# A change to a kernel

A Trainium2 kernel in raw Bass. Each change is traced through the code before it is run; then its result is given, and at the end why.

## The inputs

From the reference program:

~~~python
D_MODEL = 1024
BATCH = 1
SEQ = 256
DEPTH = 2
N_MIXERS = 2
GRID_W = 64
S5_WIDTH = D_MODEL // 2
S5_GROUP = 16
S5_STATE = 64
S5_GROUPS = S5_WIDTH // S5_GROUP
DT_MIN = 1e-3
DT_MAX = 1e-1
N_HEADS = 16
HEAD_DIM = D_MODEL // N_HEADS
WIN_ROWS_MAX = 8
WIN_COLS = 16
Q_COL_BLOCK = 16
COL_BAND = Q_COL_BLOCK + WIN_COLS
N_COL_BLOCKS = GRID_W // Q_COL_BLOCK
N_GROUPS = 4
EXPERTS_PER_GROUP = 8
TOP_K_IN_GROUP = 2
EXPERT_FF = D_MODEL // 4
PLE_DIM = 256
N_S5_LAYERS = (DEPTH + 1) // 2
N_NAT_LAYERS = DEPTH // 2
RMS_EPS = 1e-6
MASK_VALUE = -1e30
kernel_name = "hybrid_s5_natten_hmoe_encoder"
~~~

The reference program's inputs, by name, type and shape:

~~~text
x: float32 [1, 256, 1024]
p: float32 [2, 1, 256, 256]
norm_mix: float32 [2, 1024]
norm_ffn: float32 [2, 1024]
norm_ple: float32 [2, 1024]
s5_w_in: float32 [1, 1024, 512]
s5_lam_re: float32 [1, 2, 32, 64]
s5_lam_im: float32 [1, 2, 32, 64]
s5_log_dt: float32 [1, 2, 32]
s5_b_re: float32 [1, 2, 32, 64, 16]
s5_b_im: float32 [1, 2, 32, 64, 16]
s5_c_re: float32 [1, 2, 32, 16, 64]
s5_c_im: float32 [1, 2, 32, 16, 64]
s5_d: float32 [1, 512]
s5_w_out: float32 [1, 512, 2048]
nat_w_qkv: float32 [1, 1024, 3072]
nat_q_norm: float32 [1, 64]
nat_k_norm: float32 [1, 64]
nat_rpb: float32 [1, 16, 15, 31]
nat_w_o: float32 [1, 1024, 1024]
moe_w_group: float32 [2, 1024, 4]
moe_b_group: float32 [2, 4]
moe_w_expert: float32 [2, 1024, 32]
moe_b_expert: float32 [2, 32]
moe_w_gate: float32 [2, 4, 8, 1024, 256]
moe_w_up: float32 [2, 4, 8, 1024, 256]
moe_w_down: float32 [2, 4, 8, 256, 1024]
ple_w_proj: float32 [2, 256, 1024]
ple_w_gate: float32 [2, 1024, 1024]
~~~

## The kernel

This version passes the check below. Parts that the changes do not touch are left out, as marked.

~~~python
import math
from contextlib import ExitStack
import concourse.bass as bass
from concourse import mybir
F32 = mybir.dt.float32
F32R = mybir.dt.float32r
U32 = mybir.dt.uint32
I32 = mybir.dt.int32
ALU = mybir.AluOpType
ACT = mybir.ActivationFunctionType
AX = mybir.AxisListType
P = 128
D = 1024
T = 256
TT = T // P
KD = D // P
EPS = 1e-6
SG, SH, SP_ = 32, 16, 64
SW = SG * SH
L = 8
NC_ = T // L
NH, HD, GW, ROWS = 16, 64, 64, 4
WR, WC = 8, 16
MASKV = -1e30
NG, EG = 4, 8
NE = NG * EG
FF = 256
CAP = 64
GE = 4
GS = GE * CAP
NQ = NE // GE
NP = NE // 2
# ... lines 33 to 36 left out
def bc(ap, axis, n):
    dims = [list(d) for d in ap.ap]
    dims.insert(axis, [0, n])
    return bass.AP(ap.tensor, ap.offset, dims)
def program(nc, I, out):
    ctx = ExitStack()
    with ctx:
        sems = {}
        def S(name):
            if name not in sems:
                sems[name] = ctx.enter_context(nc.semaphore(name))
            return sems[name]
        base = 16512
        addr = [base]
        def at(name, shape, dtype, off):
            return nc.alloc_sbuf_tensor_at(name, shape, dtype, offset=off)
        def new(name, shape, dtype=F32):
            n = 4
            for s in shape[1:]:
                n *= s
            n = (n + 31) // 32 * 32
            t = at(name, shape, dtype, addr[0])
            addr[0] += n
            return t
        ident = new("ident", [P, P])
# ... lines 62 to 103 stand in the diff
        ring = [at(f"ring{s}", [P, RS], F32, A_R + s * RS * 4) for s in range(4)]
        ring += [at(f"ring{4 + s}", [P, RS], F32, A_XG + 16384 + s * RS * 4) for s in range(2)]
        S_OV = 5
        PS = ctx.enter_context(nc.psum_tensor("PS", [P, 8, 512], F32))
        rpbr = nc.dram_tensor("rpbr", (NH * (2 * WR - 1), 2 * WC - 1), F32, kind="Internal").ap()
# ... lines 109 to 115 left out
        IT = {}
# ... lines 117 to 162 left out
        for i in range(2):
            for e in range(NE):
                s_ = items[moe_item[i] + e][0]
                cnt_[s_] = cnt_.get(s_, 0) + 1
                nth_moe[moe_item[i] + e] = cnt_[s_]
        def arrived(eng, n):
            eng.wait_ge(loaded[items[n][0]], 48 * nth[n])
        def down_arrived(eng, n):
# ... lines 171 to 190 stand in the diff
                 I["norm_mix"][1], I["norm_ffn"][1], I["norm_ple"][1]]
        def gain_of(n):
            if n % 3 == 2:
                return gain_hi, S("gain_hi_loaded"), 16 * (n // 3 + 1)
            return gain_s, S("gain_s_loaded"), 16 * (n // 3 * 2 + n % 3 + 1)
        O1 = A_R + RS * 4
        A_T = A_R + 2 * RS * 4
        s5W = at("s5W", [P, 2, SG, L, SH], F32, A_XG)
# ... lines 199 to 206 left out
        braw = at("braw", [P, SP_, SH], F32, A_H + 8192)
# ... lines 208 to 222 left out
        wp_i = at("wp_i", [P, L], I32, O1 + 3232)
        wp = at("wp", [P, L], F32, O1 + 3264)
        cidx_i = at("cidx_i", [P, NC_], I32, O1 + 3296)
        cidx = at("cidx", [P, NC_], F32, O1 + 3424)
        t32 = at("t32", [P, 3, SG], F32, O1 + 3552)
        quarter = at("quarter", [P, 1], F32, O1 + 3936)
        zrow = at("zrow", [1, P], F32, A_S + 5632)
        pw = at("pw", [P, 7, SG, L], F32, O1 + 4096)
        sc = [at(f"sc{n}", [P, SG, NC_], F32, a_) for n, a_ in
              enumerate((A_R + 16384, A_R + 20480, A_O, A_O + 4096, A_H + 12288, O1 + 20480))]
# ... lines 233 to 267 stand in the diff
        qss = at("qss", [P, TT, 2 * NH], F32, A_W)
        qms = at("qms", [P, TT, 2 * NH], F32, A_W + 256)
        qrs = at("qrs", [P, TT, 2 * NH], F32, A_W + 512)
        qkw = at("qkw", [P, 2], F32, A_W + 1024)
        qT = at("qT", [P, NH // 2, T], F32, A_XG + 16384)
        kT = at("kT", [P, NH // 2, T], F32, A_XG + 24576)
        oT = at("oT", [P, NH // 2, T], F32, A_O)
        bias = [at("bias_a", [P, NH // 2, TT, ROWS, GW], F32, A_H),
                at("bias_b", [P, NH // 2, TT, ROWS, GW], F32, A_HI)]
        prob = at("prob", [P, 4, TT, T], F32, A_XG)
        probT = at("probT", [P, 2, 2, T], F32, A_XG + 8192)
# ... lines 279 to 292 left out
        pT = at("pT", [P, 2, T], F32, A_H)
        sg = [at(f"sg{n}", [P, 512], F32, A_H + 2048 + 2048 * n) for n in range(2)]
        pr = [at(f"pr{n}", [P, 512], F32, A_H + 6144 + 2048 * n) for n in range(2)]
        oh_ov = at("oh_ov", [P, TT, CAP], F32, A_S)
        xo = at("xo", [P, KD, CAP], F32, A_XG)
        selTo = at("selTo", [CAP, T], F32, A_XG + 2048)
        oo = at("oo", [CAP, D], F32, A_XG + 4096)
        slu = at("slu", [CAP, FF], F32, A_XG + 8192)
# ... lines 301 to 308 stand in the diff
            with eng.If(eng.value_load(many[0:1, 0:1], min_val=0, max_val=2 * T) > 0):
                if first:
                    first()
                with eng.Fori(0, NOV) as n:
                    body(n)
# ... lines 314 to 316 left out
        def load_router(eng, i):
            eng.dma_start(wr[:, :, 0:NG], kp(I["moe_w_group"][i], KD)).then_inc(S("router_loaded"), 16)
            eng.dma_start(wr[:, :, NG:], kp(I["moe_w_expert"][i], KD)).then_inc(S("router_loaded"), 16)
            eng.dma_start(rbias[:, 0:NG], bc(I["moe_b_group"][i], 0, P)).then_inc(S("router_loaded"), 16)
            eng.dma_start(rbias[:, NG:], bc(I["moe_b_expert"][i], 0, P)).then_inc(S("router_loaded"), 16)
        def seq(eng, sem):
            n = [0]
            def link(ins):
                n[0] += 1
                ins.then_inc(sem, 1)
                eng.wait_ge(sem, n[0])
# ... lines 328 to 330 left out
        def _(sp):
# ... lines 332 to 360 left out
            sp.dma_start(gain_s[:, :], bc(gains[0], 0, P)).then_inc(S("gain_s_loaded"), 16)
# ... lines 362 to 377 left out
            sp.dma_start(gain_s[:, :], bc(gains[1], 0, P)).then_inc(S("gain_s_loaded"), 16)
# ... lines 379 to 384 left out
            for i in range(2):
# ... lines 386 to 407 left out
                sp.wait_ge(S("d_done"), 2 * NP * (i + 1))
# ... lines 409 to 420 left out
        def _(pool):
# ... lines 422 to 424 left out
            pool.memset(tri[:, :], 1.0)
            pool.memset(ones[:, :], 1.0)
            link(pool.memset(negh[:, :], 0.0))
            pool.affine_select(out=ident[:, :], in_=ident[:, :], compare_op=ALU.not_equal, fill=1.0, base=0,
                               pattern=[[-1, P]], channel_multiplier=1).then_inc(S("ident_ready"), 1)
            pool.affine_select(out=tri[:, :], in_=tri[:, :], compare_op=ALU.is_gt, fill=0.0, base=0,
                               pattern=[[1, P]], channel_multiplier=-1)
            link(pool.affine_select(out=mask[:, :], in_=mask[:, :], compare_op=ALU.is_ge, fill=0.0,
                                    base=SH - 1, pattern=[[SH, L], [0, SH]], channel_multiplier=-1))
            link(pool.iota(wp_i[0:64, :], pattern=[[-1, L]], base=L - 1, channel_multiplier=0))
# ... lines 435 to 445 stand in the diff
                                        pattern=[[1, GW - WC]], channel_multiplier=-1))
                link(pool.affine_select(out=negh[b:b + 64, WC:GW], in_=negh[b:b + 64, WC:GW],
                                        compare_op=ALU.is_ge, fill=MASKV, base=WC // 2 - 1 - WC,
                                        pattern=[[-1, GW - WC]], channel_multiplier=1))
            link(pool.memset(quarter[:, :], TURN / 4))
# ... lines 451 to 480 left out
            for n in range(SG // 4):
                pool.wait_ge(S("T1_raw"), n + 1)
                tb = s5T[1][:, 4 * n:4 * n + 4, :]
                pool.affine_select(out=tb, in_=tb, compare_op=ALU.is_ge, fill=0.0, base=0,
                                   pattern=[[0, 4], [-SH, L], [0, SH]], channel_multiplier=1)\
# ... lines 486 to 498 left out
            for part in range(2):
# ... lines 500 to 513 left out
                for hh in range(hp):
                    b = bias[part][:, hh].rearrange("p a r c -> p (a r) c")
                    pool.tensor_tensor(b, b, bc(negh[:, ::-1], 1, TT * ROWS), ALU.add).then_inc(S("bias_ready"), 1)
# ... lines 517 to 524 left out
        def _(ac):
            link = seq(ac, S("act_own"))
            def load_gain(n):
                dst, sem, _ = gain_of(n)
                ac.dma_start(dst[:, :], bc(gains[n], 0, P)).then_inc(sem, 16)
# ... lines 530 to 537 left out
            def split_evict(n):
                for t, sem in enumerate(("h_T", "h_T2")):
                    for kq in range(2):
                        ac.wait_ge(S(sem), 2 * n + kq + 1)
                        ac.activation(hTh[:, 4 * kq:4 * kq + 4, P * t:P * t + P],
                                      PS[:, NB + 2 * t + kq, :].rearrange("p (k t) -> p k t", k=4),
                                      ACT.Copy).then_inc(S("hTh_ready"), 1)
            def dense_hi(n):
                q = 4 * dense.index(n)
                arrived(ac, n)
                for c in range(4):
                    if q + c >= 4:
                        ac.wait_ge(S("split_done"), q + c - 3)
                    ac.activation(dwh[:, c], dense_w(n, c)[0], ACT.Copy).then_inc(S("dense_hi"), 1)
            def norm_evict(n, dst):
                for kq in range(2):
                    ac.wait_ge(S("h_T"), 2 * n + kq + 1)
                    ac.activation(dst[:, 4 * kq:4 * kq + 4, 0:P], PS[:, NB + kq, :].rearrange("p (k t) -> p k t", k=4),
                                  ACT.Copy).then_inc(S("hT_a"), 1)
# ... lines 557 to 572 left out
            ac.activation(dec[:, :, :], bc(t32[:, 2], 2, NC_), ACT.Copy).then_inc(S("dec_ready"), 1)
# ... lines 574 to 605 left out
            for n in range(SG // 4):
                ac.wait_ge(S("T_done"), 2 * n + 2)
                ac.activation(s5T[1][:, 4 * n:4 * n + 4, :].rearrange("p g n -> p (g n)"),
                              PS[:, 2 * (n % 2) + 1, :], ACT.Copy).then_inc(S("T1_raw"), 1)
            def y_evict(k):
                ac.wait_ge(S("y_done"), k + 1)
                ac.activation(ys[:, :, 4 * k:4 * k + 4, :].rearrange("c s g h -> c g s h"),
                              PS[:, 6 + k, :].rearrange("c (g s h) -> c g s h", g=4, s=L),
                              ACT.Copy).then_inc(S("ys_part"), 1)
# ... lines 615 to 629 left out
            gelu_sq(3)
            gelu_tanh(2)
            gelu_tanh(3)
            for n in range(4):
                ac.wait_ge(S("glu_done"), n + 1)
# ... lines 635 to 648 stand in the diff
                    .then_inc(S("silu_ready"), 1)
            def out_hi(i, p):
                for n in range(2):
                    ac.wait_ge(S("d_done"), 2 * (NP * i + p) + n + 1)
                    if n == 0 and NP * i + p:
                        ac.wait_ge(S("comb_done"), NP * i + p)
                    ac.activation(ohi[:, 512 * n:512 * n + 512], PS[:, 2 + n, :], ACT.Copy)\
                        .then_inc(S("ohi_ready"), 1)
            def moe(i):
                norm_sq(1 + 3 * i)
                norm_evict(1 + 3 * i, hT)
                for t in range(TT):
                    ac.wait_ge(S("h_ready"), TT * (1 + 3 * i) + t + 1)
                    ac.activation(hhi[:, t], h[:, t, :].rearrange("p (a k) -> p k a", k=KD), ACT.Copy)\
                        .then_inc(S("hhi_ready"), 1)
                ac.wait_ge(S("top_ready"), i + 1)
                for t in range(TT):
# ... lines 666 to 684 stand in the diff
                def more(n):
                    name = lambda what: S(f"ov_{what}{i}")
                    ac.wait_ge(name("tensor"), n * 4 + 2)
                    ac.activation(slu[:, :], PS[0:CAP, 2, 0:FF], ACT.Silu).then_inc(name("silu"), 1)
                overflow(ac, i, more)
            def ple(i):
                ac.wait_ge(S("p_T"), i + 1)
                ac.activation(pT[:, :, :].rearrange("p k t -> p (k t)"), PS[:, 0, :], ACT.Copy).then_inc(S("pT_ready"), 1)
# ... lines 693 to 715 left out
            for w in range(7):
                if w < 6:
                    dense_hi(IT["qkv"][w])
                if w:
# ... lines 720 to 723 left out
                    ac.activation(dst, PS[:, 2 * (v_ % 2), :], ACT.Copy).then_inc(S("qkv_a"), 1)
# ... lines 725 to 755 left out
        def _(ve):
            link = seq(ve, S("dve_own"))
            tt = ve.tensor_tensor
            ts = ve.tensor_scalar
            stt = ve.scalar_tensor_tensor
            def norm_scale(n):
                ve.wait_ge(S("ss_ready"), TT * (n + 1))
                ts(ms[:, 0:TT], ss[:, 0:TT], 1.0 / D, EPS, ALU.mult, ALU.add).then_inc(S("ms_ready"), 1)
# ... lines 764 to 788 left out
            ve.tensor_copy(ldtb[:, :, :], bc(ldt[:, :], 2, SP_)).then_inc(S("ldt_wide"), 1)
# ... lines 790 to 803 left out
            ts(v[4], v[4], math.pi / 2, None, ALU.add).then_inc(S("ang_ready"), 1)
# ... lines 805 to 812 left out
            ts(pw[:, 2], pw[:, 2], 0.25, None, ALU.add).then_inc(S("phase_ready"), 1)
            ve.wait_ge(S("ss_ready"), TT)
            ts(ms[:, 0:TT], ss[:, 0:TT], 1.0 / D, EPS, ALU.mult, ALU.add).then_inc(S("ms_ready"), 1)
# ... lines 816 to 869 left out
            def mask_T(n):
                ve.wait_ge(S("T_done"), 2 * n + 1)
                tt(s5T[0][:, 4 * n:4 * n + 4, :], PS[:, 2 * (n % 2), :].rearrange("p (g n) -> p g n", g=4),
                   bc(mask[:, :], 1, 4), ALU.mult).then_inc(S("T0_ready"), 1)
# ... lines 874 to 904 left out
            stt(ta, qi, -1.0, S_, ALU.mult, ALU.mult).then_inc(S("S_ready"), 1)
# ... lines 906 to 945 left out
            def route(i):
# ... lines 947 to 960 left out
                for t in range(TT):
                    link(ve.tensor_reduce(ch[:, t, :], eo[:, t, :].rearrange("p (g e) -> p e g", g=NG), AX.X, ALU.add))
                for t in range(TT):
                    link(ve.max(emx[:, t, :], ch[:, t, :]))
                    link(ve.max_index(eix[:, t, :], emx[:, t, :], ch[:, t, :]))
                for j in range(2):
                    link(ve.tensor_copy(ef[:, j, :], eix[:, :, j]))
                    link(stt(eid[:, j, :], gf[:, :], float(EG), ef[:, j, :], ALU.mult, ALU.add))
                link(ts(ngm[:, :], gmx[:, :, 0], -1.0, None, ALU.mult))
                tt(dlt[:, :], emx[:, :, 1], emx[:, :, 0], ALU.subtract).then_inc(S("top_ready"), 1)
                for j in range(2):
                    for t in range(TT):
# ... lines 973 to 983 stand in the diff
                    link(tt(v2[:, :, :] if r < T // CAP - 1 else slot[:, :, :], v2[:, :, :], dst, ALU.add))
                link(ts(qoff[:, :], iota_e[:, 0:NQ], -float(GS), None, ALU.mult))
                link(tt(slotq[:, :, :, :], bc(slot[:, :, :], 1, NQ), bc(bc(qoff[:, :], 2, 2), 3, TT), ALU.add))
                ve.tensor_reduce(past[:, :], pr1[:, :, :], AX.XY, ALU.add).then_inc(S("past_ready"), 1)
                ve.wait_ge(S("past_ready"), i + 1)
            def token_weights(i):
                ve.wait_ge(S("gex_ready"), i + 1)
                link(stt(den[:, :], e21[:, :], 1.0, gsum[:, :], ALU.add, ALU.mult))
                link(ve.reciprocal(wgt[:, 0, :], den[:, :]))
                link(tt(wgt[:, 1, :], e21[:, :], wgt[:, 0, :], ALU.mult))
                for t in range(TT):
                    link(ts(wtok[:, t, :], eq[:, 0, t, :], wgt[:, 0, t:t + 1], None, ALU.mult))
                    ins = stt(wtok[:, t, :], eq[:, 1, t, :], wgt[:, 1, t:t + 1], wtok[:, t, :], ALU.mult, ALU.add)
                    ins.then_inc(S("wtok_ready"), 1)
                ve.wait_ge(S("wtok_ready"), TT * (i + 1))
            def select(i, q):
                n = NQ * i + q
# ... lines 1001 to 1013 stand in the diff
                    ve.wait_ge(S("st0_written"), i + 1)
                    ve.tensor_copy(wslot[:, 0, :], PS[:, 6, 0:2]).then_inc(S("st0_ready"), 1)
                else:
                    ve.wait_ge(S("m_written"), MIX[i, "W", q] + 1)
                    ve.tensor_copy(wslot[:, q % 2, :], PS[:, 1, 0:2]).then_inc(S("m_evicted"), 1)
                    ve.wait_ge(S("m_evicted"), MIX[i, "W", q] + 1)
# ... lines 1020 to 1025 stand in the diff
                    ve.wait_ge(S("m_written"), MIX[i, "S", q] + 1)
                    ve.tensor_copy(dst, PS[:, 1, :]).then_inc(S("m_evicted"), 1)
            def actT_evict(i, p):
                ve.wait_ge(S("m_written"), MIX[i, "T", p] + 1)
                if NP * i + p:
                    ve.wait_ge(S("d_done"), 2 * (NP * i + p))
                ve.tensor_copy(actT[:, :, :].rearrange("p k s -> p (k s)"), PS[:, 1, 0:2 * P])\
                    .then_inc(S("m_evicted"), 1)
            def gate(i, p):
                ve.wait_ge(S("silu_ready"), NP * i + p + 1)
                stt(act[:, p % 2], act[:, p % 2], wslot[:, p // 2 % 2, p % 2:p % 2 + 1],
                    PS[:, 0, FF:2 * FF].rearrange("p (f k) -> p k f", k=2), ALU.mult, ALU.mult)\
                    .then_inc(S("act_ready"), 1)
            def out_lo(i, p):
                for n in range(2):
                    ve.wait_ge(S("ohi_ready"), 2 * (NP * i + p) + n + 1)
# ... lines 1042 to 1044 left out
            def moe(i):
# ... lines 1046 to 1058 left out
                ts(many[:, :], PS[0:1, 4, 0:1], 1.0, None, ALU.min).then_inc(S("many_ready"), 1)
                select(i, 1)
                for p in range(NP):
                    q, o_ = divmod(p, 2)
# ... lines 1063 to 1076 left out
                ve.wait_ge(S("comb_done"), NP * (i + 1))
# ... lines 1078 to 1083 left out
                def more(n):
                    name = lambda what: S(f"ov_{what}{i}")
                    for j in range(2):
                        for t in range(TT):
# ... lines 1088 to 1090 left out
                            else:
                                stt(oh_ov[:, t, :], iota_slot[:, 0:CAP], slot[:, 1, t:t + 1], oh_ov[:, t, :],
                                    ALU.is_equal, ALU.add).then_inc(name("vector"), 1)
                        ve.wait_ge(name("vector"), n * 10 + 2 * j + 2)
                    ts(slot[:, :, :], slot[:, :, :], -float(CAP), None, ALU.add).then_inc(name("vector"), 1)
# ... lines 1096 to 1099 left out
                    ve.tensor_copy(wso[:, :], PS[0:CAP, 1, T:T + 1]).then_inc(name("vector"), 1)
# ... lines 1101 to 1108 left out
                    ve.tensor_copy(oo[:, :].rearrange("p (b n) -> p b n", b=2), PS[0:CAP, 0:2, :]).then_inc(name("vector"), 1)
# ... lines 1110 to 1151 left out
            for t in range(TT):
                ve.wait_ge(S("sq_ready"), t + 1)
                ve.tensor_reduce(qss[:, t, :], sq[:, :, :], AX.X, ALU.add).then_inc(S("qss_ready"), 1)
                ve.wait_ge(S("qss_ready"), t + 1)
                ts(qms[:, t, :], qss[:, t, :], 1.0 / HD, EPS, ALU.mult, ALU.add).then_inc(S("qms_ready"), 1)
            qkv_evict(5)
            for t in range(TT):
                ve.wait_ge(S("qrs_ready"), t + 1)
                tt(qk[:, t], qk[:, t], bc(qrs[:, t, :], 2, HD), ALU.mult).then_inc(S("qkn_ready"), 1)
# ... lines 1161 to 1166 left out
            def scores(a):
# ... lines 1168 to 1177 left out
                ve.tensor_reduce(mx[:, b, :], prob[:, b], AX.X, ALU.max, negate=True).then_inc(S("mx_ready"), 1)
# ... lines 1179 to 1206 left out
        def _(pe):
            mm = pe.matmul
# ... lines 1209 to 1221 left out
            def dense_mm(n, b0):
                q = 4 * dense.index(n)
                for c in range(4):
                    pe.wait_ge(S("dense_lo"), q + c + 1)
                    for k in range(2):
                        for t in range(TT):
                            r = slice(P * t, P * t + P)
                            lo = dense_w(n, c)[1][:, k, :]
                            for w, (a_, b_) in enumerate(((hTh, lo), (hTl, dwh[:, c, k, :]), (hTh, dwh[:, c, k, :]))):
                                ins = mm(PS[:, b0 + t, :], a_[:, 2 * c + k, r], b_, start=(c, k, w) == (0, 0, 0),
                                         stop=(c, k, w) == (3, 1, 2))
                    ins.then_inc(S("split_done"), 1)
            pe.wait_ge(S("ident_ready"), 1)
            pe.wait_ge(S("lam_loaded"), 48)
            for c in range(2):
                pe.transpose(PS[:, 4, SG * c:SG * c + SG], lam[:, c].rearrange("g d p -> g (d p)"), ident[0:SG, 0:SG])
# ... lines 1238 to 1249 stand in the diff
            w_in = ring[0][:, 0:KD * SW].rearrange("p (k n) -> p k n", k=KD)
            for a in range(4):
                for k in range(KD):
                    ins = mm(PS[:, 4 + a // 2, T * (a % 2):T * (a % 2) + T], w_in[:, k, P * a:P * a + P],
                             s5hT[:, k, :], start=k == 0, stop=k == KD - 1)
            ins.then_inc(S("u_done"), 1)
            pe.wait_ge(S("c_loaded"), 64)
            for c in range(2):
                for a in range(4):
                    ins = pe.transpose(PS[:, 6 + c, P * a:P * a + P],
                                       craw[:, c, a].rearrange("p d n -> p (d n)"), ident[:, :])
                ins.then_inc(S("c_T"), 1)
            def weights_T(n):
# ... lines 1263 to 1265 left out
                for gg in range(2):
                    for c in range(2):
                        o_ = 256 * gg + 128 * c
# ... lines 1269 to 1358 left out
            for n in range(4):
                t, c = divmod(n, 2)
                if n >= 2:
                    pe.wait_ge(S("glu_used"), n - 1)
                for k in range(4):
                    if n == 0:
                        pe.wait_ge(S("gelu_ready"), k + 1)
                    for w in range(2):
                        wv = ring[w][:, 0:4 * D].rearrange("p (k n) -> p k n", k=4)
# ... lines 1368 to 1388 stand in the diff
                    pe.wait_ge(S("m_evicted"), MIX[i, "W", q])
                for o_ in range(2):
                    for t in range(TT):
                        for h_ in range(2):
                            c = P * o_ + CAP * h_
                            e = GE * q + 2 * o_ + h_
                            ins = mm(PS[CAP * h_:CAP * h_ + CAP, b, o_:o_ + 1], sel[:, t, c:c + CAP].bitcast(F32),
                                     wtok[:, t, e:e + 1], start=t == 0, stop=t == 1)
                if q:
                    ins.then_inc(S("m_written"), 1)
            def sel_transposes(i, q):
                b = 7 if q == 0 else 1
                if q:
                    pe.wait_ge(S("m_evicted"), MIX[i, "S", q])
                for o_ in range(2):
                    for t in range(TT):
                        ins = pe.transpose(PS[:, b, T * o_ + P * t:T * o_ + P * t + P],
                                           sel[:, t, P * o_:P * o_ + P].bitcast(F32), ident[:, :])
                ins.then_inc(S("st0_written") if q == 0 else S("m_written"), 1)
            def gate_up(i, p, k0, k1):
                n = NP * i + p
                q, o_ = divmod(p, 2)
                wv = []
                for h_ in range(2):
                    it = moe_item[i] + 2 * p + h_
# ... lines 1414 to 1428 stand in the diff
                pe.wait_ge(S("act_ready"), NP * i + p + 1)
                pe.wait_ge(S("m_evicted"), MIX[i, "T", p])
                for k in range(2):
                    ins = pe.transpose(PS[:, 1, P * k:P * k + P], act[:, p % 2, k, :], ident[:, :])
                ins.then_inc(S("m_written"), 1)
            def down(i, p, n):
                wd = []
                for h_ in range(2):
                    it = moe_item[i] + 2 * p + h_
# ... lines 1438 to 1440 left out
                if n == 0:
                    pe.wait_ge(S("m_evicted"), MIX[i, "T", p] + 1)
                    if NP * i + p:
                        pe.wait_ge(S("olo_ready"), 2 * (NP * i + p))
# ... lines 1445 to 1449 left out
            def combine(i, p):
                q, o_ = divmod(p, 2)
                if q == 0:
                    pe.wait_ge(S("st0_ready"), 2 * (i + 1))
                else:
                    pe.wait_ge(S("m_evicted"), MIX[i, "S", q] + 1)
                for n in range(2):
                    pe.wait_ge(S("olo_ready"), 2 * (NP * i + p) + n + 1)
                    for t in range(TT):
                        for w, o_half in enumerate((ohi, olo)):
                            ins = mm(PS[:, 4 + 2 * t + n, :], selT[:, q % 2, o_, P * t:P * t + P],
                                     o_half[:, 512 * n:512 * n + 512], start=(p, w) == (0, 0),
                                     stop=(p, w) == (NP - 1, 1))
                ins.then_inc(S("comb_done"), 1)
            def moe(i):
                norm_T(1 + 3 * i)
                pe.wait_ge(S("router_loaded"), 64 * (i + 1))
                for t in range(TT):
                    for k in range(KD):
                        ins = mm(PS[:, 0, (NG + NE) * t:(NG + NE) * (t + 1)], hT[:, k, P * t:P * t + P], wr[:, k, :],
                                 start=k == 0, stop=k == KD - 1)
                ins.then_inc(S("logits_done"), 1)
# ... lines 1472 to 1482 stand in the diff
                mm(PS[0:1, 4, 0:1], past[:, :], ones[:, 0:1], start=True, stop=True).then_inc(S("past_done"), 1)
# ... lines 1484 to 1493 stand in the diff
                        combine(i, p - 2)
                    if p:
                        down(i, p - 1, 0)
                    if more_:
                        if o_:
                            sel_transposes(i, q + 1)
                        else:
# ... lines 1501 to 1508 stand in the diff
                down(i, NP - 1, 1)
                combine(i, NP - 1)
                def more(n):
# ... lines 1512 to 1521 stand in the diff
                        ins = mm(PS[0:CAP, 1, T:T + 1], oh_ov[:, t, :], wtok[:, t, bass.ds(n % NE, 1)],
                                 start=t == 0, stop=t == 1)
                    ins.then_inc(name("tensor"), 1)
                    s = S_OV
                    pe.wait_ge(S(f"ov_loaded{i}"), n * 48 + 48)
                    pe.wait_ge(name("vector"), n * 10 + 6)
                    wv = ring[s][:, 0:4096].rearrange("p (u k f) -> p u k f", u=2, k=KD)
                    for u in range(2):
                        for k in range(KD):
                            ins = mm(PS[0:CAP, 2, FF * u:FF * u + FF], xo[:, k, :], wv[:, u, k, :],
# ... lines 1532 to 1628 left out
            for n in range(4):
# ... lines 1630 to 1634 left out
                wv = ring[items[IT["wo"][c]][0]][:, 0:4096].rearrange("p (k n) -> p k n", k=KD)
# ... lines 1636 to 1658 left out
~~~

## The check

Each version is built for the chip and then run in the instruction-level simulator with its race detector on. The run must end, and the outputs must be finite and agree with the reference within bounds. A version can fail by a data race, a semaphore race, a deadlock, NaN or inf, wrong values, a read of memory that it has not written, or a refusal by the build. The simulator fills memory that was never written with NaN and refuses most reads of bytes that still belong to an earlier tile.

## Change 1, to the kernel above

~~~diff
--- before.py
+++ after.py
@@ -62,42 +62,45 @@
         tri = new("tri", [P, P])
         mhalf = new("mhalf", [P, 32])
         ones = new("ones", [P, P])
-        iota_slot = new("iota_slot", [P, GS])
-        iota_i = at("iota_i", [P, GS], I32, base + 160000)
-        iota_e = new("iota_e", [P, NE])
+        iota_slot = new("iota_slot", [P, 2 * T])
+        iota_i = at("iota_i", [P, 2 * T], I32, base + 160000)
+        iota_e = iota_slot[:, 0:NE]
         negh = new("negh", [P, 64])
         ss = new("ss", [P, 4])
         ms = new("ms", [P, 4])
         rstd = new("rstd", [P, 4])
         slot = new("slot", [P, 2, TT])
-        wtok = new("wtok", [P, TT, NE])
         wslot = new("wslot", [P, 2, 2])
         slotq = new("slotq", [P, NQ, 2, TT])
         qoff = new("qoff", [P, NQ])
         many = new("many", [1, 1], I32)
         dskip = new("dskip", [P, SW // P])
-        assert addr[0] <= base + 4096, addr[0] - base
-        A0 = base + 4096
+        assert addr[0] <= base + 4352, addr[0] - base
+        A0 = base + 4352
         x = at("x", [P, TT, D], F32, A0)
         A_H = A0 + 8192
         hhi = at("hhi", [P, TT, KD, P], F32R, A_H)
         hlo = at("hlo", [P, TT, KD, P], F32R, A_H + 8192)
         A_XG = A_H + 16384
-        xg = at("xg", [P, 2, KD, GS], F32, A_XG)
+        xg = at("xg", [P, KD, 2 * T], F32, A_XG)
+        xw = at("xw", [P, 2, KD, 2 * CAP], F32, A_H + 8192)
         hT = at("hT", [P, KD, T], F32, A_XG)
         A_HI = A_XG + 32768
         A_O = A_HI + 32768
-        ohi = at("ohi", [P, D], F32R, A_O)
-        olo = at("olo", [P, D], F32R, A_O + 4096)
+        ohi = at("ohi", [P, D], F32R, A_H)
+        olo = at("olo", [P, D], F32R, A_H + 4096)
         h = at("h", [P, TT, D], F32, A_O)
         A_S = A_O + 8192
         sel = at("sel", [P, TT, GS], F32R, A_S)
         selT = at("selT", [P, 2, 2, T], F32R, A_S + 2048)
+        pick = at("pick", [P, TT, 2 * T], F32R, A_S + 2048)
         gain_s = at("gain_s", [P, D], F32, A_S)
         gain_hi = at("gain_hi", [P, D], F32, A_HI)
         A_W = A_S + 2048 + 4096
         act = at("act", [P, 2, 2, P], F32, A_W)
         actT = at("actT", [P, 2, P], F32, A_W + 2048)
+        first = at("first", [1, NE], I32, A_W + 3072)
+        wtok = at("wtok", [P, TT, NE], F32, A_W + 3200)
         A_R = A_W + 5632
         RS = 6144
         assert A_R + 4 * RS * 4 <= 229368
@@ -171,20 +174,14 @@
             eng.wait_ge(down_loaded[items[n][0]], 16 * nth_moe[n])
         MIX = {}
         for i in range(2):
-            for u in range(4):
-                MIX[i, "K", 0, u] = len(MIX)
             for p_ in range(NP):
                 q_, o_ = divmod(p_, 2)
-                more_ = q_ + 1 < NQ
-                if more_:
-                    MIX[i, "K", q_ + 1, 2 * o_] = len(MIX)
                 if p_:
                     MIX[i, "T", p_ - 1] = len(MIX)
-                if more_:
+                if q_ + 1 < NQ:
                     MIX[i, "S" if o_ else "W", q_ + 1] = len(MIX)
-                    MIX[i, "K", q_ + 1, 2 * o_ + 1] = len(MIX)
             MIX[i, "T", NP - 1] = len(MIX)
-        FIRST_BANKS = (1, 2, 3, 5)
+        XG_BANKS = (1, 2, 3, 5)
         V_BANK = (0, 5, 0, 2)
         block = ctx.enter_context(nc.Block())
         gains = [I["norm_mix"][0], I["norm_ffn"][0], I["norm_ple"][0],
@@ -233,35 +230,40 @@
         ys = at("ys", [P, L, 8, SH], F32, A_XG + 24576)
         yT = [at(f"yT{n}", [P, SW // P, T], F32, A_XG + 4096 * n) for n in range(5)]
         glu = [at(f"glu{n}", [P, 512], F32, A_XG + 20480 + 2048 * n) for n in range(2)]
-        RX = A_XG + 8192
         wr = at("wr", [P, KD, NG + NE], F32, A_W + 4096)
         rbias = at("rbias", [P, NG + NE], F32, A_W + 5248)
-        gl = at("gl", [P, TT, 8], F32, RX + 1312)
-        el = at("el", [P, TT, NE], F32, RX + 1376)
-        gmx = at("gmx", [P, TT, 8], F32, RX + 1632)
-        gix = at("gix", [P, TT, 8], U32, RX + 1696)
-        gf = at("gf", [P, TT], F32, RX + 1760)
-        oh = at("oh", [P, TT, NG], F32, RX + 1792)
-        eo = at("eo", [P, TT, NE], F32, RX + 1824)
-        ch = at("ch", [P, TT, EG], F32, RX + 2080)
-        emx = at("emx", [P, TT, 8], F32, RX + 2144)
-        eix = at("eix", [P, TT, 8], U32, RX + 2208)
-        ef = at("ef", [P, 2, TT], F32, RX + 2272)
-        eid = at("eid", [P, 2, TT], F32, RX + 2304)
-        gex = at("gex", [P, TT, NG], F32, RX + 2336)
-        gsum = at("gsum", [P, TT], F32, RX + 2368)
-        dlt = at("dlt", [P, TT], F32, RX + 2400)
-        e21 = at("e21", [P, TT], F32, RX + 2432)
-        wgt = at("wgt", [P, 2, TT], F32, RX + 2464)
-        ngm = at("ngm", [P, TT], F32, RX + 2496)
-        eq = at("eq", [P, 2, TT, NE], F32, RX + 2528)
-        msk = at("msk", [P, TT, NE], F32, RX + 3040)
-        pos = at("pos", [P, TT, NE], F32, RX + 3296)
-        ptmp = at("ptmp", [P, 2, TT, NE], F32, RX + 3552)
-        pch = at("pch", [P, 2, TT], F32, RX + 4064)
-        val = at("val", [P, 2, TT], F32, RX + 4096)
-        v2 = at("v2", [P, 2, TT], F32, RX + 4128)
-        den = at("den", [P, TT], F32, RX + 4160)
+        gl = at("gl", [P, TT, 8], F32, A_W + 0)
+        el = at("el", [P, TT, NE], F32, A_W + 64)
+        gmx = at("gmx", [P, TT, 8], F32, A_W + 320)
+        gix = at("gix", [P, TT, 8], U32, A_W + 384)
+        gf = at("gf", [P, TT], F32, A_W + 448)
+        oh = at("oh", [P, TT, NG], F32, A_W + 480)
+        eo = at("eo", [P, TT, NE], F32, A_W + 512)
+        ch = at("ch", [P, TT, EG], F32, A_W + 768)
+        emx = at("emx", [P, TT, 8], F32, A_W + 832)
+        eix = at("eix", [P, TT, 8], U32, A_W + 896)
+        ef = at("ef", [P, 2, TT], F32, A_W + 960)
+        eid = at("eid", [P, 2, TT], F32, A_W + 992)
+        gex = at("gex", [P, TT, NG], F32, A_W + 1024)
+        gsum = at("gsum", [P, TT], F32, A_W + 1056)
+        dlt = at("dlt", [P, TT], F32, A_W + 1088)
+        e21 = at("e21", [P, TT], F32, A_W + 1120)
+        wgt = at("wgt", [P, 2, TT], F32, A_W + 1152)
+        ngm = at("ngm", [P, TT], F32, A_W + 1184)
+        eq = at("eq", [P, 2, TT, NE], F32, A_W + 1216)
+        msk = at("msk", [P, TT, NE], F32, A_W + 1728)
+        ptmp = at("ptmp", [P, 2, TT, NE], F32, A_W + 1984)
+        pos = at("pos", [P, TT + 1, NE], F32, A_W + 2496)
+        begin = at("begin", [P, NE + 1], F32, A_W + 2880)
+        pch = at("pch", [P, 2, TT], F32, A_W + 3456)
+        bch = at("bch", [P, 2, TT], F32, A_W + 3488)
+        cslot = at("cslot", [P, 2, TT], F32, A_W + 3520)
+        shift = at("shift", [P, 2, TT], F32, A_W + 3552)
+        val = at("val", [P, 2, TT], F32, A_W + 3584)
+        v2 = at("v2", [P, 2, TT], F32, A_W + 3616)
+        den = at("den", [P, TT], F32, A_W + 3648)
+        pr1 = at("pr1", [P, 2, TT], F32, A_W + 3680)
+        past = at("past", [P, 1], F32, A_W + 3712)
         qk = at("qk", [P, TT, 2 * NH, HD], F32, A_HI)
         vt = at("vt", [P, TT, D], F32, A_HI + 16384)
         sq = at("sq", [P, 2 * NH, HD], F32, A_HI + 24576)
@@ -301,8 +303,6 @@
         wso = at("wso", [CAP, 1], F32, A_XG + 9216)
         acto = at("acto", [CAP, FF], F32, A_XG + 9248)
         actTo = at("actTo", [P, 2, CAP], F32, A_XG + 10272)
-        pr1 = at("pr1", [P, 2, TT], F32, RX + 4192)
-        past = at("past", [P, 1], F32, RX + 4224)
         NOV = (T // CAP - 1) * NE
         def overflow(eng, i, body, first=None, last=None):
             eng.wait_ge(S("many_ready"), i + 1)
@@ -435,11 +435,10 @@
             link(pool.iota(wp_i[64:P, :], pattern=[[1, L]], base=0, channel_multiplier=0))
             link(pool.iota(cidx_i[0:64, :], pattern=[[1, NC_]], base=0, channel_multiplier=0))
             link(pool.iota(cidx_i[64:P, :], pattern=[[-1, NC_]], base=NC_ - 1, channel_multiplier=0))
-            link(pool.iota(iota_i[:, :], pattern=[[1, GS]], base=0, channel_multiplier=0))
+            link(pool.iota(iota_i[:, :], pattern=[[1, 2 * T]], base=0, channel_multiplier=0))
             pool.tensor_copy(wp[:, :], wp_i[:, :])
             pool.tensor_copy(cidx[:, :], cidx_i[:, :])
             pool.tensor_copy(iota_slot[:, :], iota_i[:, :])
-            pool.tensor_copy(iota_e[:, :], iota_i[:, 0:NE])
             for b in (0, 64):
                 link(pool.affine_select(out=negh[b:b + 64, 0:GW - WC], in_=negh[b:b + 64, 0:GW - WC],
                                         compare_op=ALU.is_ge, fill=MASKV, base=WC // 2,
@@ -635,14 +634,24 @@
                 if n >= 2:
                     ac.wait_ge(S("glu_used"), n - 1)
                 ac.activation(glu[n % 2][:, :], PS[:, 5 + 2 * (n % 2), :], ACT.Sigmoid).then_inc(S("sig_ready"), 1)
-            def gather_evict(i, q, u):
-                m = MIX[i, "K", q, u]
-                b = FIRST_BANKS[u] if q == 0 else 1
-                ac.wait_ge(S("m_written"), m + 1)
-                ac.activation(xg[:, q % 2, 2 * u:2 * u + 2, :].rearrange("p k s -> p (k s)"), PS[:, b, :],
-                              ACT.Copy).then_inc(S("m_evicted"), 1)
+            def gather_evict(i, k):
+                ac.wait_ge(S("xg_written"), KD * i + k + 1)
+                ac.activation(xg[:, k, :], PS[:, XG_BANKS[k % 4], :], ACT.Copy).then_inc(S("xg_ready"), 1)
+            def windows(i, p):
+                n = NP * i + p
+                if p >= 2:
+                    ac.wait_ge(S("gu_done"), n - 1)
+                else:
+                    ac.wait_ge(S("xg_ready"), KD * (i + 1))
+                    ac.wait_ge(S("first_ready"), i + 1)
+                for h_ in range(2):
+                    f = ac.value_load(first[0:1, 2 * p + h_:2 * p + h_ + 1], min_val=0, max_val=2 * T - CAP)
+                    ac.activation(xw[:, p % 2, :, CAP * h_:CAP * h_ + CAP], xg[:, :, bass.ds(f, CAP)], ACT.Copy)\
+                        .then_inc(S("xw_ready"), 1)
             def silu(i, p):
                 ac.wait_ge(S("gu_done"), NP * i + p + 1)
+                if p == 0:
+                    ac.wait_ge(S("wtok_ready"), TT * (i + 1))
                 if NP * i + p >= 2:
                     ac.wait_ge(S("m_written"), MIX[(NP * i + p - 2) // NP, "T", (p - 2) % NP] + 1)
                 ac.activation(act[:, p % 2], PS[:, 0, 0:FF].rearrange("p (f k) -> p k f", k=2), ACT.Silu)\
@@ -666,19 +675,17 @@
                     ac.activation(gex[:, t, :], gl[:, t, 0:NG], ACT.Exp, bias=ngm[:, t:t + 1],
                                   accum_out=gsum[:, t:t + 1])
                 ac.activation(e21[:, :], dlt[:, :], ACT.Exp).then_inc(S("gex_ready"), 1)
-                for u in range(4):
-                    gather_evict(i, 0, u)
+                for k in range(KD):
+                    gather_evict(i, k)
+                windows(i, 0)
                 for p in range(NP):
-                    q, o_ = divmod(p, 2)
-                    if q + 1 < NQ:
-                        gather_evict(i, q + 1, 2 * o_)
+                    if p + 1 < NP:
+                        windows(i, p + 1)
                     silu(i, p)
                     if p:
                         out_hi(i, p - 1)
                     if p == NP - 1:
                         load_gain(2 + 3 * i)
-                    if q + 1 < NQ:
-                        gather_evict(i, q + 1, 2 * o_ + 1)
                 out_hi(i, NP - 1)
                 moe_more(i)
             def moe_more(i):
@@ -973,11 +980,23 @@
                         link(ts(eq[:, j, t, :], iota_e[:, :], eid[:, j, t:t + 1], None, ALU.is_equal))
                 tt(msk[:, :, :], eq[:, 0], eq[:, 1], ALU.add).then_inc(S("msk_ready"), 1)
                 ve.wait_ge(S("pos_done"), i + 1)
-                link(ve.tensor_copy(pos[:, :, :], PS[:, 0, 0:TT * NE].rearrange("p (t n) -> p t n", t=TT)))
-                for j in range(2):
-                    link(tt(ptmp[:, j], eq[:, j], pos[:, :, :], ALU.mult))
-                    link(ve.tensor_reduce(pch[:, j, :], ptmp[:, j], AX.X, ALU.add))
-                link(stt(v2[:, :, :], eid[:, :, :], float(CAP), pch[:, :, :], ALU.mult, ALU.add))
+                link(ve.tensor_copy(pos[:, :, :], PS[:, 0, 0:(TT + 1) * NE].rearrange("p (t n) -> p t n", t=TT + 1)))
+                ve.memset(begin[:, 0:1], 0.0)
+                link(ve.tensor_tensor_scan(begin[:, 1:NE + 1], pos[:, TT, :], ones[:, 0:NE], 0.0, ALU.add, ALU.mult))
+                link(tt(ptmp[:, :, :, :], eq[:, :, :, :], bc(pos[:, 0:TT, :], 1, 2), ALU.mult))
+                link(ve.tensor_reduce(pch[:, :, :], ptmp[:, :, :, :], AX.X, ALU.add))
+                link(tt(ptmp[:, :, :, :], eq[:, :, :, :], bc(bc(begin[:, 0:NE], 1, TT), 1, 2), ALU.mult))
+                link(ve.tensor_reduce(bch[:, :, :], ptmp[:, :, :, :], AX.X, ALU.add))
+                link(tt(cslot[:, :, :], pch[:, :, :], bch[:, :, :], ALU.add))
+                for t in range(TT):
+                    ts(pick[:, t, :], iota_slot[:, :], cslot[:, 0, t:t + 1], None, ALU.is_equal).then_inc(S("pick_own"), 1)
+                    ve.wait_ge(S("pick_own"), TT * i + t + 1)
+                    stt(pick[:, t, :], iota_slot[:, :], cslot[:, 1, t:t + 1], pick[:, t, :].bitcast(F32), ALU.is_equal,
+                        ALU.add).then_inc(S("pick_ready"), 1)
+                ts(first[:, :], begin[0:1, 0:NE], float(2 * T - CAP), None, ALU.min).then_inc(S("first_ready"), 1)
+                link(ts(shift[:, :, :], bch[:, :, :], -float(2 * T - CAP), 0.0, ALU.add, ALU.max))
+                link(tt(shift[:, :, :], shift[:, :, :], pch[:, :, :], ALU.add))
+                link(stt(v2[:, :, :], eid[:, :, :], float(CAP), shift[:, :, :], ALU.mult, ALU.add))
                 for r in range(1, T // CAP):
                     dst = pr1[:, :, :] if r == 1 else val[:, :, :]
                     link(ts(dst, pch[:, :, :], float(r * CAP), float((NE - 1) * CAP), ALU.is_ge, ALU.mult))
@@ -1001,13 +1020,13 @@
                 if q == 1:
                     ve.wait_ge(S("st0_written"), i + 1)
                 elif q:
-                    ve.wait_ge(S("m_written"), MIX[i, "K", q - 1, 3] + 1)
-                for t in range(TT):
-                    ts(sel[:, t, :], iota_slot[:, :], slotq[:, q, 0, t:t + 1], None, ALU.is_equal)\
+                    ve.wait_ge(S("m_written"), MIX[i, "S", q - 1] + 1)
+                for t in range(TT):
+                    ts(sel[:, t, :], iota_slot[:, 0:GS], slotq[:, q, 0, t:t + 1], None, ALU.is_equal)\
                         .then_inc(S("sel_own"), 1)
                 for t in range(TT):
                     ve.wait_ge(S("sel_own"), n * 4 + t + 1)
-                    stt(sel[:, t, :], iota_slot[:, :], slotq[:, q, 1, t:t + 1], sel[:, t, :].bitcast(F32), ALU.is_equal,
+                    stt(sel[:, t, :], iota_slot[:, 0:GS], slotq[:, q, 1, t:t + 1], sel[:, t, :].bitcast(F32), ALU.is_equal,
                         ALU.add).then_inc(S("sel_own"), 1)
             def weights_evict(i, q):
                 if q == 0:
@@ -1020,6 +1039,7 @@
             def selT_evict(i, q):
                 dst = selT[:, q % 2].rearrange("p a t -> p (a t)")
                 if q == 0:
+                    ve.wait_ge(S("xg_written"), KD * (i + 1))
                     ve.wait_ge(S("st0_written"), i + 1)
                     ve.tensor_copy(dst, PS[:, 7, :]).then_inc(S("st0_ready"), 1)
                 else:
@@ -1238,12 +1258,12 @@
             pe.wait_ge(S("ldt_wide"), 1)
             pe.transpose(PS[:, 5, 0:SG], ldtb[:, :, :].rearrange("g d p -> g (d p)"), ident[0:SG, 0:SG]).then_inc(S("prm_T"), 1)
             pe.wait_ge(S("b_loaded"), 32)
-            pick = ident[:, :].rearrange("k (c d j b) -> k c d b j", c=2, d=2, j=4)
+            turn = ident[:, :].rearrange("k (c d j b) -> k c d b j", c=2, d=2, j=4)
             for hh in range(SH):
                 for d in range(2):
                     ins = mm(PS[64 * d:64 * d + 64, 2 + hh // 8, 64 * (hh % 8):64 * (hh % 8) + 64]
                              .rearrange("p (c b j) -> p c b j", c=2, j=4),
-                             braw[:, :, hh], pick[:, :, d], start=True, stop=True)
+                             braw[:, :, hh], turn[:, :, d], start=True, stop=True)
             ins.then_inc(S("b_T"), 1)
             norm_T(0)
             arrived(pe, IT["w_in"])
@@ -1368,21 +1388,20 @@
                         ins = mm(PS[:, 4 + 2 * (n % 2) + w, :], yT[4][:, k, P * t:P * t + P],
                                  wv[:, k, 512 * c:512 * c + 512], start=k == 0, stop=k == 3)
                 ins.then_inc(S("glu_done"), 1)
-            def gather(i, q, u):
-                m = MIX[i, "K", q, u]
-                b = FIRST_BANKS[u] if q == 0 else 1
-                if q:
-                    pe.wait_ge(S("m_evicted"), m)
-                if u == 0:
-                    pe.wait_ge(S("sel_own"), (NQ * i + q) * 4 + 4)
-                for kk in range(2):
+            def gather(i, k):
+                n = KD * i + k
+                if k >= 4:
+                    pe.wait_ge(S("xg_ready"), n - 3)
+                for t in range(TT):
+                    if k == 0:
+                        pe.wait_ge(S("pick_ready"), TT * i + t + 1)
                     for w, half in enumerate((hhi, hlo)):
-                        for t in range(TT):
-                            ins = mm(PS[:, b, GS * kk:GS * kk + GS], half[:, t, 2 * u + kk, :], sel[:, t, :],
-                                     start=(w, t) == (0, 0), stop=(w, t) == (1, 1))
-                ins.then_inc(S("m_written"), 1)
+                        ins = mm(PS[:, XG_BANKS[k % 4], :], half[:, t, k, :], pick[:, t, :],
+                                 start=(t, w) == (0, 0), stop=(t, w) == (1, 1))
+                ins.then_inc(S("xg_written"), 1)
             def slot_weights(i, q):
                 b = 6 if q == 0 else 1
+                pe.wait_ge(S("sel_own"), (NQ * i + q) * 4 + 4)
                 if q == 0:
                     pe.wait_ge(S("wtok_ready"), TT * (i + 1))
                 else:
@@ -1414,15 +1433,14 @@
                     if k0 == 0:
                         arrived(pe, it)
                     wv.append(ring[items[it][0]][:, 0:4096].rearrange("p (u k f) -> p k u f", u=2, k=KD))
-                if k0 == 0 and n:
-                    pe.wait_ge(S("act_ready"), n)
+                if k0 == 0:
+                    pe.wait_ge(S("xw_ready"), 2 * n + 2)
+                    if n:
+                        pe.wait_ge(S("act_ready"), n)
                 for k in range(k0, k1):
-                    if o_ == 0 and k % 2 == 0:
-                        pe.wait_ge(S("m_evicted"), MIX[i, "K", q, k // 2] + 1)
                     for h_ in range(2):
-                        c = P * o_ + CAP * h_
                         ins = mm(PS[CAP * h_:CAP * h_ + CAP, 0, :].rearrange("p (u f) -> p u f", u=2),
-                                 xg[:, q % 2, k, c:c + CAP], wv[h_][:, k], start=k == 0, stop=k == KD - 1)
+                                 xw[:, p % 2, k, CAP * h_:CAP * h_ + CAP], wv[h_][:, k], start=k == 0, stop=k == KD - 1)
                 if k1 == KD:
                     ins.then_inc(S("gu_done"), 1)
             def act_transposes(i, p):
@@ -1472,11 +1490,13 @@
                 pe.wait_ge(S("msk_ready"), i + 1)
                 mm(PS[:, 0, 0:NE], tri[:, :], msk[:, 0], start=True, stop=True)
                 mm(PS[:, 0, NE:2 * NE], ones[:, :], msk[:, 0], start=True, stop=False)
-                mm(PS[:, 0, NE:2 * NE], tri[:, :], msk[:, 1], start=False, stop=True).then_inc(S("pos_done"), 1)
+                mm(PS[:, 0, NE:2 * NE], tri[:, :], msk[:, 1], start=False, stop=True)
+                mm(PS[:, 0, 2 * NE:3 * NE], ones[:, :], msk[:, 0], start=True, stop=False)
+                mm(PS[:, 0, 2 * NE:3 * NE], ones[:, :], msk[:, 1], start=False, stop=True).then_inc(S("pos_done"), 1)
                 pe.wait_ge(S("hhi_ready"), TT * (i + 1))
                 pe.wait_ge(S("hlo_ready"), TT * (i + 1))
-                for u in range(4):
-                    gather(i, 0, u)
+                for k in range(KD):
+                    gather(i, k)
                 slot_weights(i, 0)
                 sel_transposes(i, 0)
                 pe.wait_ge(S("past_ready"), i + 1)
@@ -1484,10 +1504,7 @@
                 for p in range(NP):
                     q, o_ = divmod(p, 2)
                     more_ = q + 1 < NQ
-                    gate_up(i, p, 0, 4)
-                    if more_:
-                        gather(i, q + 1, 2 * o_)
-                    gate_up(i, p, 4, KD)
+                    gate_up(i, p, 0, KD)
                     if p:
                         act_transposes(i, p - 1)
                     if p >= 2:
@@ -1501,8 +1518,6 @@
                             slot_weights(i, q + 1)
                     if p:
                         down(i, p - 1, 1)
-                    if more_:
-                        gather(i, q + 1, 2 * o_ + 1)
                 act_transposes(i, NP - 1)
                 combine(i, NP - 2)
                 down(i, NP - 1, 0)
@@ -1512,10 +1527,9 @@
                     name = lambda what: S(f"ov_{what}{i}")
                     pe.wait_ge(name("vector"), n * 10 + 5)
                     for k in range(KD):
-                        for q, h_half in enumerate((hhi, hlo)):
-                            for t in range(TT):
-                                mm(PS[:, 0, CAP * k:CAP * k + CAP], h_half[:, t, k, :].bitcast(F32), oh_ov[:, t, :],
-                                   start=(q, t) == (0, 0), stop=(q, t) == (1, 1))
+                        for t in range(TT):
+                            mm(PS[:, 0, CAP * k:CAP * k + CAP], h[:, t, k::KD], oh_ov[:, t, :],
+                               start=t == 0, stop=t == 1)
                     for t in range(TT):
                         mm(PS[0:CAP, 1, P * t:P * t + P], oh_ov[:, t, :], ident[:, :], start=True, stop=True)
                     for t in range(TT):
~~~

### Trace

1. The diff in order.
 - Constants: `iota_slot` grows to `[P, 2*T]`, `iota_e` becomes a view, `wtok` moves to A_W, and A0 moves 256 bytes.
 - Tiles: `xg` becomes `[P, KD, 512]`. `xw` is placed over `hlo`, `ohi`/`olo` over `hhi`, `pick` over `selT`, and `first` at A_W+3072.
 - MIX loses its "K" entries; XG_BANKS is (1,2,3,5).
 - Router scratch moves from A_XG+8192 to A_W.
 - Pool: a longer iota, one copy dropped.
 - ACT: new `gather_evict` and `windows`, and a wait in `silu`.
 - DVE: a scan, `pick`, `first` and `shift`; waits change in `select` and `selT_evict`.
 - PE: `turn`, `gather`, `slot_weights`, `gate_up`, a third count group, and `h` in the overflow.

2. Persistent bytes against `addr[0] <= base + 4352`. ident, tri and ones are 1536; mhalf 128 gives 1664; iota_slot 2048 gives 3712; negh 3968; ss, ms, rstd 4064; slot 4096; wslot 4128; slotq 4256; qoff 4288; many 4320; dskip 4352. Equality passes.
 A_R = 16512+4352+8192+16384+32768+32768+8192+6144+5632 = 130944, and adding 98304 gives 229248, under 229368.

3. Scratch inside A_W. eq ends at 1728, msk 1984, ptmp 2496, pos (3·32·4=384) 2880, begin (132) 3012, first 3072–3200, wtok 3456, past 3716; wr starts at 4096. No mutual overlap. `act` is 0–2048 and `actT` 2048–3072, so both cover scratch.
 Can `silu` overwrite `eq` or `wgt` while they are read? `if p == 0: ac.wait_ge(S("wtok_ready"), TT * (i + 1))` follows their last DVE reads. `actT` covers `begin`, whose last reader signals `first_ready`; ACT waits on that before `xw_ready`, which gates the PE work behind T,0. Both close.

4. Counting. PE writes three sequential groups in bank 0, each starting with `start=True` after the previous one is complete, so clearing bits harms no open group; the Trainium skill's PSUM page says only bits are cleared, not data. Row 2 is total per expert on all partitions. The scan with add then multiply by ones gives inclusive sums into `begin[:, 1:33]`, with `begin[0]=0`. The memset is unlinked, but the linked scan follows it on the same in-order engine, before any reader. The broadcasts have three free dims, as in `slotq`.

5. Slots. There are 512 choices, so `cslot` covers 0..511 exactly and every `xg` column is filled. The window start is min(begin, 448). With begin = 100 shift is 0. With begin = 480 shift is 32, the expert holds at most 32 tokens, and pch+32 stays under 64. The overflow tests use `pch`, and an expert with shift above zero cannot exceed 64. Window rows belonging to another expert are finite and meet a zero `wslot`. Values hold.

6. `pick` over `selT` and half of `gain_s`. The gain is consumed before `h_ready`, hence before logits and `pick`. `selT_evict` at q=0 adds `ve.wait_ge(S("xg_written"), KD * (i + 1))`, so all pick reads are complete. For i=1 the earlier `selT` reads precede `comb_done`.

7. Gather: k=0..3 use banks 1,2,3,5. k=4 waits `xg_ready` ≥ 1, so bank 1 is evicted; k=7 waits 4. For i=1, k=4, n=12 waits 9. Is bank 2 free when `down` writes it, and bank 1 when `slot_weights(1)` does? PE first passes `xw_ready` ≥ 2, and ACT incremented it only after `xg_ready` ≥ 8. Closed. `xg` over `hT`: logits precede gather in PE order, and MATMULs complete in program order by the TensorE page of the Trainium skill.

8. Windows. p=0 and 1 wait on `xg_ready` 8(i+1), hence `hlo` is read out before `xw` covers it. p=2 waits `gu_done` ≥ 1, which is pair 0 in the same slot; p=15 waits 14. PE waits 2n+2: 2, 4, …, 32 for i=0. ACT issues windows(p+1) before silu(p), and its wait concerns pair p-1, already completed by silu(p-1). No cycle. `value_load` of `first` follows `first_ready`, in int32, the type that `many` uses. About 64 unrolled loads ask for registers; how the builder recycles them is not printed.

9. MIX: p=0 gives W,1 = 0; p=1 gives T,0 = 1 and S,1 = 2; p=2 gives T,1 and W,2; last comes T,15. PE order is act_transposes, then sel_transposes or slot_weights: the same. Only DVE now increments `m_evicted`. `select(q)` waits for S,q-1, the last reader of `sel` now that gather has gone; this index is earlier than the old K,q-1,3, so no new block. `slot_weights` takes the removed `sel_own` wait: 4, 8, …. The DVE loop lines are left out; their old order satisfied stricter waits.

10. `ohi` over `hhi`: `out_hi(i,0)` waits `d_done`, behind all gathers. PLE's `pT` at A_H waits `p_T`, behind the combines in PE order. The overflow no longer uses `hhi`; `h` at A_O is now not overwritten by `ohi`, and `h[:, t, k::KD]` picks a·8+k, matching `"p (a k) -> p k a"`. Overflow's `xo` over `xg` comes after `comb_done`.

11. Names: PE's old local `pick` would have shadowed the tile in `gather`; it is renamed `turn`. `first` in `overflow` is a parameter of that function alone. `iota_e` is sliced as an AP. `iota_i` now spans O1+20992..23040, inside `sc[5]`, which it touched already; other early tiles there are left out.

12. Nothing followed led to a fault. The riskiest new access is `xw` written over `hlo`, closed by `ac.wait_ge(S("xg_ready"), KD * (i + 1))`; next is scratch under `act`, closed by the `wtok_ready` wait. What remains is the builder's handling of many `value_load` registers and the unseen lines. The version should pass.

Verdict before the run: it passes the check (chance of passing: 78 in 100).

### Result

The version passed the check. It also gave the right result on a Trainium2 chip.

## Why change 1 passed

A near version failed with a data race:

~~~text
RaceCondition: Single-core race (core 0)
WRITE(xg_68) without proper synchronization with prior op READ(eq_159) which is DVE instruction #183, but this WRITE is only synchronized with DVE instructions through #162.
Prior Instruction I-2854 : DVE TensorScalarPtr wait:S[dve_own]>=95 out=[dt.float32@wtok_82_set:[[64, 128], [1, 32]]] in=[dt.float32@eq_159_set:[[128, 128], [1, 32]], dt.float32@wgt_157_set:[[4, 128], [1, 1]]] op0=AluOpType.mult reverse0=False op1=AluOpType.bypass reverse1=False apply_transpose=False is_tensor_scalar_addr=False is_scalar_tensor_tensor=False is_tensor_tensor_scan=False negate_second_output=False  update:S[dve_own]++1
[cut]
~~~

From that version to this one (the hunks that bear on the fault; one other is left out):

~~~diff
--- before.py
+++ after.py
@@ -231,37 +231,38 @@
         yT = [at(f"yT{n}", [P, SW // P, T], F32, A_XG + 4096 * n) for n in range(5)]
         glu = [at(f"glu{n}", [P, 512], F32, A_XG + 20480 + 2048 * n) for n in range(2)]
-        RX = A_XG + 8192
         wr = at("wr", [P, KD, NG + NE], F32, A_W + 4096)
         rbias = at("rbias", [P, NG + NE], F32, A_W + 5248)
-        gl = at("gl", [P, TT, 8], F32, RX + 1312)
-        el = at("el", [P, TT, NE], F32, RX + 1376)
-        gmx = at("gmx", [P, TT, 8], F32, RX + 1632)
-        gix = at("gix", [P, TT, 8], U32, RX + 1696)
-        gf = at("gf", [P, TT], F32, RX + 1760)
-        oh = at("oh", [P, TT, NG], F32, RX + 1792)
-        eo = at("eo", [P, TT, NE], F32, RX + 1824)
-        ch = at("ch", [P, TT, EG], F32, RX + 2080)
-        emx = at("emx", [P, TT, 8], F32, RX + 2144)
-        eix = at("eix", [P, TT, 8], U32, RX + 2208)
-        ef = at("ef", [P, 2, TT], F32, RX + 2272)
-        eid = at("eid", [P, 2, TT], F32, RX + 2304)
-        gex = at("gex", [P, TT, NG], F32, RX + 2336)
-        gsum = at("gsum", [P, TT], F32, RX + 2368)
-        dlt = at("dlt", [P, TT], F32, RX + 2400)
-        e21 = at("e21", [P, TT], F32, RX + 2432)
-        wgt = at("wgt", [P, 2, TT], F32, RX + 2464)
-        ngm = at("ngm", [P, TT], F32, RX + 2496)
-        eq = at("eq", [P, 2, TT, NE], F32, RX + 2528)
-        msk = at("msk", [P, TT, NE], F32, RX + 3040)
-        ptmp = at("ptmp", [P, 2, TT, NE], F32, RX + 3552)
-        pos = at("pos", [P, TT + 1, NE], F32, RX + 4256)
-        begin = at("begin", [P, NE + 1], F32, RX + 4640)
-        bch = at("bch", [P, 2, TT], F32, RX + 4800)
-        cslot = at("cslot", [P, 2, TT], F32, RX + 4832)
-        shift = at("shift", [P, 2, TT], F32, RX + 4864)
-        pch = at("pch", [P, 2, TT], F32, RX + 4064)
-        val = at("val", [P, 2, TT], F32, RX + 4096)
-        v2 = at("v2", [P, 2, TT], F32, RX + 4128)
-        den = at("den", [P, TT], F32, RX + 4160)
+        gl = at("gl", [P, TT, 8], F32, A_W + 0)
+        el = at("el", [P, TT, NE], F32, A_W + 64)
+        gmx = at("gmx", [P, TT, 8], F32, A_W + 320)
+        gix = at("gix", [P, TT, 8], U32, A_W + 384)
+        gf = at("gf", [P, TT], F32, A_W + 448)
+        oh = at("oh", [P, TT, NG], F32, A_W + 480)
+        eo = at("eo", [P, TT, NE], F32, A_W + 512)
+        ch = at("ch", [P, TT, EG], F32, A_W + 768)
+        emx = at("emx", [P, TT, 8], F32, A_W + 832)
+        eix = at("eix", [P, TT, 8], U32, A_W + 896)
+        ef = at("ef", [P, 2, TT], F32, A_W + 960)
+        eid = at("eid", [P, 2, TT], F32, A_W + 992)
+        gex = at("gex", [P, TT, NG], F32, A_W + 1024)
+        gsum = at("gsum", [P, TT], F32, A_W + 1056)
+        dlt = at("dlt", [P, TT], F32, A_W + 1088)
+        e21 = at("e21", [P, TT], F32, A_W + 1120)
+        wgt = at("wgt", [P, 2, TT], F32, A_W + 1152)
+        ngm = at("ngm", [P, TT], F32, A_W + 1184)
+        eq = at("eq", [P, 2, TT, NE], F32, A_W + 1216)
+        msk = at("msk", [P, TT, NE], F32, A_W + 1728)
+        ptmp = at("ptmp", [P, 2, TT, NE], F32, A_W + 1984)
+        pos = at("pos", [P, TT + 1, NE], F32, A_W + 2496)
+        begin = at("begin", [P, NE + 1], F32, A_W + 2880)
+        pch = at("pch", [P, 2, TT], F32, A_W + 3456)
+        bch = at("bch", [P, 2, TT], F32, A_W + 3488)
+        cslot = at("cslot", [P, 2, TT], F32, A_W + 3520)
+        shift = at("shift", [P, 2, TT], F32, A_W + 3552)
+        val = at("val", [P, 2, TT], F32, A_W + 3584)
+        v2 = at("v2", [P, 2, TT], F32, A_W + 3616)
+        den = at("den", [P, TT], F32, A_W + 3648)
+        pr1 = at("pr1", [P, 2, TT], F32, A_W + 3680)
+        past = at("past", [P, 1], F32, A_W + 3712)
         qk = at("qk", [P, TT, 2 * NH, HD], F32, A_HI)
         vt = at("vt", [P, TT, D], F32, A_HI + 16384)
@@ -652,4 +651,6 @@
             def silu(i, p):
                 ac.wait_ge(S("gu_done"), NP * i + p + 1)
+                if p == 0:
+                    ac.wait_ge(S("wtok_ready"), TT * (i + 1))
                 if NP * i + p >= 2:
                     ac.wait_ge(S("m_written"), MIX[(NP * i + p - 2) // NP, "T", (p - 2) % NP] + 1)
~~~

The weak place is the memory that `eq`, `wgt` and the other router scratch share with later tiles. `token_weights` reads `eq` and `wgt` on DVE after `gex_ready`. By then the new one-pass gather can already be evicting into `xg`. In the near version `eq` stood at `RX + 2528`, with RX = A_XG + 8192, so at A_XG + 10720, inside the 16384 bytes of `xg[P, KD, 2*T]`. `gather_evict` waits only on `xg_written`. That chain carries DVE's progress up to the `pick` writes (or the earlier scratch), not up to `wtok`. The message says this: `WRITE(xg_68)` against `READ(eq_159)` by the instruction that writes `wtok_82`, synchronized only through DVE #162 where #183 is needed.

This version moves the scratch to A_W, out of `xg`. There `act[P, 2, 2, P]` takes bytes 0 to 2048, which cover `wgt` at 1152 and `eq` at 1216 to 1728. The half of `act` from 1024 to 2048, which `silu(i, 1)` writes, is the one over them. Its `gu_done` wait already follows PE's `wtok_ready` wait in `slot_weights(i, 0)`, which PE passes before any `gate_up` of the layer. The added `if p == 0: ac.wait_ge(S("wtok_ready"), TT * (i + 1))` states the same order on ACT directly: the second `wtok_ready` increment of a layer sits on the last reader of `eq` and `wgt`. The rule, an explicit order for reused bytes, comes from the message.

The trace in hindsight. The forecast was right. Step 3 came nearest to the fault: it asked whether `silu` could overwrite `eq` or `wgt` and closed that with the `wtok_ready` wait. It did not mention that moving the scratch out of `xg` removes the other overlap; step 7 checked `xg` only over `hT`.

Step 9 holds in "this index is earlier than the old K,q-1,3": in the old numbering S,1 was 9 and K,1,3 was 10, and in the new one S,1 is 2, so the new wait asks for less of PE's sequence than the old one did.

The pass settles the doubts over `value_load` registers, the left-out DVE loop and `iota_i` within `sc[5]`, for the simulator and for the one reported chip run. Steps 8, 9 and 11 rested on those.

To carry over. When a buffer grows or a stage moves earlier, list every scratch tile whose bytes it covers, and check that the overwriting engine waits for the last reader on the other engine, here the `wtok` computation, rather than for an earlier product of that engine.
